# A change to a kernel

A Trainium2 kernel in Tile. Each change is traced through the code before it is run; then its result is given, and at the end why.

## The inputs

From the reference program:

~~~python
D_MODEL = 1024
BATCH = 1
SEQ = 512
DEPTH = 2
CHUNK = 64
N_META = 16
N_HEADS_A = 8
HEAD_DIM = 64
D_A = N_HEADS_A * HEAD_DIM
N_IDX_HEADS = 8
IDX_DIM = HEAD_DIM
TOPK_MAX = 256
POOL_WINDOWS = (2, 4, 8, 16)
N_POOL_GROUPS = len(POOL_WINDOWS)
D_B = D_MODEL // 2
POOL_GROUP_DIM = D_B // N_POOL_GROUPS
Q_BLOCK = 128
ROPE_THETA = 10000.0
EPS = 1e-6
NEG_INF = -1e30
IN_WIDTHS = (D_A, HEAD_DIM, HEAD_DIM, D_A, D_B, D_B, N_IDX_HEADS * IDX_DIM, IDX_DIM, N_IDX_HEADS, 2 * D_MODEL)
D_IN = sum(IN_WIDTHS)
kernel_name = 'hybrid_dsa_pool_gated_block'
_drawn_inputs = setup_inputs
def setup_inputs(seed: int = 0) -> dict:
    key = jax.random.key(seed)
    ks = jax.random.split(key, 12)
    def nrm(k, shape, scale):
        return scale * jax.random.normal(k, shape, jnp.float32)
    return {
        'x': nrm(ks[0], (BATCH, SEQ, D_MODEL), 1.0),
        'meta_tokens': nrm(ks[1], (N_META, D_MODEL), 1.0),
        'norm_gain': 1.0 + nrm(ks[2], (DEPTH, D_MODEL), 0.05),
        'w_in': nrm(ks[3], (DEPTH, D_MODEL, D_IN), D_MODEL ** -0.5),
        'q_norm_gain': 1.0 + nrm(ks[4], (DEPTH, HEAD_DIM), 0.05),
        'k_norm_gain': 1.0 + nrm(ks[5], (DEPTH, HEAD_DIM), 0.05),
        'pool_w': nrm(ks[6], (DEPTH, N_POOL_GROUPS, POOL_GROUP_DIM, POOL_GROUP_DIM), POOL_GROUP_DIM ** -0.5),
        'pool_b': nrm(ks[7], (DEPTH, D_B), 0.02),
        'pool_scale': 1.0 + nrm(ks[8], (DEPTH, D_B), 0.1),
        'w_branch_a': nrm(ks[9], (DEPTH, D_A, D_MODEL), D_A ** -0.5),
        'w_branch_b': nrm(ks[10], (DEPTH, D_B, D_MODEL), D_B ** -0.5),
        'w_out': nrm(ks[11], (DEPTH, D_MODEL, D_MODEL), D_MODEL ** -0.5),
    }
def setup_inputs(seed=0):
    import zlib
    import numpy as np
    out = dict(_drawn_inputs(seed))
    spreads = {}
    factors = {'q_norm_gain': 8.0, 'k_norm_gain': 8.0, 'pool_b': 6.016}
    for name, (base, spread) in spreads.items():
        noise = np.random.default_rng([zlib.crc32(name.encode()), seed]).standard_normal(out[name].shape)
        drawn = base * np.exp(spread * noise) if base else spread * noise
        out[name] = jnp.asarray(drawn.astype(out[name].dtype))
    for name, factor in factors.items():
        out[name] = (out[name] * factor).astype(out[name].dtype)
    return out
~~~

## The kernel

This version passes the check below. Parts that the changes do not touch are left out, as marked.

~~~python
from collections import deque
from contextlib import ExitStack
import concourse.bass as bass
import concourse.tile as tile
from concourse import mybir
from concourse._compat import with_exitstack
F32 = mybir.dt.float32
F32R = mybir.dt.float32r
AF = mybir.ActivationFunctionType
OP = mybir.AluOpType
AX = mybir.AxisListType
def mark(label):
    pass
D = 1024
KT = D // 128
T = 528
NM = 16
NH = 8
HD = 64
EPS = 1e-6
BIG = 1e30
TAKEN = -3e38
IDX_SCALE = (NH ** -0.5) * (HD ** -0.5)
TOK = [(0, 16), (16, 128), (144, 128), (272, 128), (400, 128)]
# ... lines 25 to 45 stand in the diff
    def bank(tag, dt=F32):
        return psum.tile([128, 512], dt, tag=tag, name=tag, bufs=BANKS[tag])
    def w_rows(w, c0, cols):
        return w.rearrange("(k p) e -> p k e", p=128)[:, :, c0:c0 + cols]
    chunks = []
    for l in range(2):
        wi = w_rows(w_in[l], 0, w_in.shape[2])
        chunks.append([(wi[:, :, 512:640], 0), (wi[:, :, 2688:2816], 128)])
# ... lines 54 to 60 left out
    raws, ready = {}, {}
    def w_load():
# ... lines 63 to 66 left out
        kt = chunks[c][0][0].shape[1]
        cols = 2048 // kt
        raws[c] = []
        for s in range(2):
            r = wpool.tile([128, kt // 2, cols], F32, tag="raw", name="raw", bufs=3)
            for src, o in chunks[c]:
                nc.sync.dma_start(r[:, :, o:o + src.shape[2]], src[:, s * kt // 2:(s + 1) * kt // 2, :])
            raws[c].append(r)
    prep_q = deque()
    def w_prep_enqueue():
        c = W["prep"]
        if c >= len(chunks):
            return
        W["prep"] += 1
        kt = chunks[c][0][0].shape[1]
        cols = 2048 // kt
# ... lines 83 to 108 stand in the diff
    rate = [1]
    def later(fn, n=2):
        pend.append((count[0] + n, fn))
    def pump(n=1):
        for _ in range(n):
            while fill:
                try:
                    next(fill[0])
                    break
# ... lines 118 to 144 stand in the diff
    def drain():
        while fill:
            pump()
    warm = one.tile([128, 1], F32, name="warm")
    ones = one.tile([128, 1], F32, name="ones")
    dve.memset(ones, 1.0)
    act.activation(warm, ones, AF.Exp)
# ... lines 152 to 154 left out
    xt = one.tile([128, 4, D], F32, tag="C", name="xt")
# ... lines 156 to 172 left out
    ctab = consts[:, 328:648].rearrange("p (t d) -> p t d", t=5)
    stab = consts[:, 648:968].rearrange("p (t d) -> p t d", t=5)
# ... lines 175 to 178 left out
    parT = one.tile([128, 32], F32, name="parT")
    psc = one.tile([128, 8], F32, name="psc")
    res = one.tile([128, KT, T], F32, name="res")
# ... lines 182 to 185 left out
    wab = one.tile([128, 4, NH], F32, name="wab")
    wsg = one.tile([128, 4, NH], F32, name="wsg")
    Cq = one.tile([128, 5, 64], F32, name="Cq")
    Sq = one.tile([128, 5, 64], F32, name="Sq")
# ... lines 190 to 192 left out
    def small(n, name):
        return tmp.tile([128, n], F32, tag=f"sm{n}", name=name, bufs=6)
    def tables(l):
        gk = tmp.tile([128, 64], F32, tag="gk", name="gk", bufs=1)
        gp.tensor_scalar(gk, gains[:, 1, l], -0.125, None, op0=OP.mult)
        gq = gains[:, 0, l]
        def bc(g):
            return g[:, None, :].to_broadcast([128, 5, 64])
        def sw(g):
            return g.rearrange("p (a d) -> p a d", a=2)[:, None, ::-1, :].to_broadcast([128, 5, 2, 32])
        s4 = stab.rearrange("p t (a d) -> p t a d", a=2)
        for tab, g, w in ((Ck, gk, Sk), (Cq, gq, Sq)):
            gp.tensor_tensor(tab, ctab, bc(g), op=OP.mult)
            gp.tensor_tensor(w.rearrange("p t (a d) -> p t a d", a=2), s4, sw(g), op=OP.mult)
    def inv_rms(o, i, n):
        gp.tensor_scalar(o, i, 1.0 / n, EPS, op0=OP.mult, op1=OP.add)
        gp.tensor_tensor(o, o, mhalf[:o.shape[0], :1].to_broadcast(list(o.shape)), op=OP.pow)
    HT = {}
    def norm_half(l, hf, rstd):
        a, n = (0, HB) if hf == 0 else (HB, T - HB)
        rb = bank("a")
        for t in ((0, 1, 2) if hf == 0 else (3, 4)):
            s, m = TOK[t]
            pe.transpose(rb[:, s - a:s - a + m], rstd[:m, t:t + 1].to_broadcast([m, 128]), ident[:m, :m])
# ... lines 217 to 228 stand in the diff
        o = s - hf * HB
        hi, lo = HT[hf]
        ps = bank("d")
        for k in range(KT):
            for j, (h, ww) in enumerate(((hi, w[0]), (hi, w[1]), (lo, w[0]))):
                pe.matmul(ps[:m, :256], h[:, k, o:o + m], ww[:, k, :], start=k == 0 and j == 0,
                          stop=k == KT - 1 and j == 2)
        return ps
    def dense(w, mt_, hf, o, n, rhs, kt=KT):
        ps = bank("d")
        hi, lo = rhs
        wh, wl = w
        for k in range(kt):
            lh, ll = wh[:, k, mt_ * 128:(mt_ + 1) * 128], wl[:, k, mt_ * 128:(mt_ + 1) * 128]
            for j, (a, b) in enumerate(((lh, hi), (lh, lo), (ll, hi))):
                pe.matmul(ps[:, :n], a, b[:, k, o:o + n], start=k == 0 and j == 0, stop=k == kt - 1 and j == 2)
        return ps
    def swapped(ap, h):
        return ap.rearrange("p (h a d) -> p h a d", h=h, a=2)[:, :, ::-1, :]
    def kv_post(l, t, ps):
        s, m = TOK[t]
        p2 = ps[:m, :256].rearrange("p (g c) -> p g c", g=2)[:, :, 0:64]
        sq = tmp.tile([128, 64], F32, tag="tt", name="sq", bufs=6)
        ss = small(1, "ss")
        act.activation(sq[:m], ps[:m, 0:64], AF.Square, accum_out=ss[:m])
        rk = small(1, "rk")
        inv_rms(rk[:m], ss[:m], HD)
        t1 = tmp.tile([128, HB], F32, tag="tt", name="t1", bufs=6)
        t2 = tmp.tile([128, HB], F32, tag="tt", name="t2", bufs=6)
        v1 = t1[:m, :128].rearrange("p (g d) -> p g d", g=2)
        for g, (C, S) in enumerate(((Ck, Sk), (ctab, stab))):
            dve.tensor_tensor(v1[:, g], p2[:, g], C[:m, t], op=OP.mult)
            dve.tensor_tensor(t2[:m, 64 * g:64 * g + 64].rearrange("p (a d) -> p a d", a=2),
                              p2[:, g].rearrange("p (a d) -> p a d", a=2)[:, ::-1, :],
                              S[:m, t].rearrange("p (a d) -> p a d", a=2), op=OP.mult)
        if t:
            act.activation(V[:, t - 1, :], ps[:, 64:128], AF.Copy, scale=0.5)
            act.activation(wab[:, t - 1], ps[:, 192:200], AF.Abs, scale=IDX_SCALE)
            act.activation(wsg[:, t - 1], ps[:, 192:200], AF.Sign)
        else:
            act.activation(VM, ps[:m, 64:128], AF.Copy, scale=0.5)
            def meta_values():
                rp = bank("a")
                pe.matmul(rp[:, :64], repl, VM, start=True, stop=True)
# ... lines 273 to 285 stand in the diff
                pe.transpose(tp[:, j * 128:j * 128 + m], ks[:m, j, :], identr[:m, :m])
# ... lines 287 to 299 stand in the diff
            ss = small(4, "ss4")
# ... lines 301 to 324 stand in the diff
        for hh in range(4):
            h = 4 * g + hh
            r = tmp.tile([128, 544], F32, tag="L", name="r", bufs=LB)
            for o, w in KPARTS[i]:
                ps = bank("a")
                pe.matmul(ps[:, :w], qS[:, hh, :], KI[0][:, 0, o:o + w], start=True, stop=False)
# ... lines 331 to 355 stand in the diff
            dve.tensor_scalar(SC[i], SC[i], TAKEN, BIG, op0=OP.not_equal, op1=OP.mult)
            if i == 0:
                dve.memset(SC[0][0:64, n - 64:n], BIG)
        yield
    QS = {}
    SIL = {}
    split_q = []
    def attention(ensure):
# ... lines 364 to 390 stand in the diff
                dve.tensor_scalar(pms[i][:, 2 * j + hh, :], L[hh][:, 0:16], rs[:, hh:hh + 1], None, op0=OP.mult)
            st[u] = L
        def turn(u):
            i = u // 4
            L = st[u]
            pts = []
            for b0 in range(1, i + 2, 2):
                bs = [b for b in (b0, b0 + 1) if b <= i + 1]
                tp = bank("a")
                for x_, b in enumerate(bs):
                    for p in range(2):
                        c = (2 * x_ + p) * 128
                        pe.transpose(tp[:, c:c + 128], L[p][:, TOK[b][0]:TOK[b][0] + 128], ident)
                pt = tmp.tile([128, 4, 128], F32, tag="P", name="pt", bufs=3)
                act.copy(pt[:, :2 * len(bs)], tp[:, :256 * len(bs)].rearrange("p (a c) -> p a c", c=128))
                pts.append((bs, pt))
            st[u] = pts
        def values(u):
            i, j = divmod(u, 4)
            if j == 0:
                pvs[i] = bank("v")
            for bs, pt in st.pop(u):
                for x_, b in enumerate(bs):
                    for p in range(2):
                        pe.matmul(pvs[i][64 * p:64 * p + 64, j * 128:(j + 1) * 128], V[:, b - 1, :],
                                  pt[:, 2 * x_ + p, :], start=j == 0 and b == 1, stop=False, skip_group_check=True)
        def meta_turn(i):
            tp = bank("a")
            pe.transpose(tp[:, :128], pms[i].rearrange("p h c -> p (h c)"), ident)
            pt = tmp.tile([128, 128], F32, tag="ptm", name="ptm", bufs=1)
            act.copy(pt, tp[:, :128])
            pms[i] = pt
        def meta_values(i):
# ... lines 424 to 441 stand in the diff
                    meta_turn(u // 4)
            yield
    def meta_attn(qm):
        ps = bank("a")
# ... lines 446 to 451 stand in the diff
        act.activation(lt[:, :16], ps[:, :16], AF.Exp, scale=-1.0, bias=mn, accum_out=sm)
        yield
        rs = small(1, "mrs")
        dve.reciprocal(rs, sm)
        dve.tensor_scalar(lt[:, :16], lt[:, :16], rs, None, op0=OP.mult)
        yield
# ... lines 458 to 468 stand in the diff
        yield
    ss0 = one.tile([128, 5], F32, name="ss0")
    rstd = one.tile([128, 5], F32, name="rstd0")
    dve.memset(ss0, 1.0)
    junk = one.tile([128, D], F32, tag="Ahi", name="junk")
    junk2 = one.tile([128, D], F32, tag="D", name="junk2")
    def x_half(hf):
        a, n = (0, HB) if hf == 0 else (HB, T - HB)
        ts_ = (0, 1, 2) if hf == 0 else (3, 4)
        for t in ts_:
            s, m = TOK[t]
            src = mt if t == 0 else xt[:, t - 1, :]
            if t:
                act.activation(junk[:m], src, AF.Square, accum_out=ss0[:m, t:t + 1])
            else:
                dve.scalar_tensor_tensor(junk2[:m], src, 1.0, src, op0=OP.mult, op1=OP.mult,
                                         accum_out=ss0[:m, t:t + 1])
        c = slice(0, 3) if hf == 0 else slice(3, 5)
        inv_rms(rstd[:, c], ss0[:, c], D)
        for k in range(KT):
            tp = bank("d" if k % 2 else "a")
            for t in ts_:
                s, m = TOK[t]
                src = mt if t == 0 else xt[:, t - 1, :]
                pe.transpose(tp[:, s - a:s - a + m], src[:, k * 128:(k + 1) * 128], ident[:m, :m])
            (act.copy if k % 2 else dve.tensor_copy)(res[:, k, a:a + n], tp[:, :n])
    mark("start")
    tp = bank("a")
    pe.transpose(tp[:, :32], par, ident[:32, :32])
    dve.tensor_copy(parT, tp[:, :32])
    dve.tensor_scalar(psc, parT[:, 24:32], 0.5, None, op0=OP.mult)
    w_prep_enqueue()
    x_half(0)
    flush_prep()
# ... lines 503 to 538 stand in the diff
            index_queries(t, 1, w)
            group_done()
        if l == 0:
            qm = one.tile([128, NH, 16], F32R, name="qm")
        def queries(g):
            mark(f"{l}q")
            w = chunk()
            for t in range(0 if l == 0 else 1, 5):
                if t == 0:
# ... lines 548 to 554 stand in the diff
        for c in range(2):
            w = chunk()
            for mi in range(2):
                j = 2 * c + mi
                for hf, a, n, o in halves:
# ... lines 560 to 587 stand in the diff
                j = 2 * c + mi
                u = tmp.tile([128, 544], F32, tag="L", name="u", bufs=LB)
                gp.memset(u[:, 0:16], 0.0)
                for hf, a, n, o in full:
# ... lines 592 to 610 stand in the diff
        SIL["a"] = sa
        for c in range(2):
            w = chunk()
            for mi in range(2):
                j = 2 * c + mi
                for hf, a, n, o in halves:
# ... lines 617 to 623 stand in the diff
            tables(1)
        mark(f"{l}mergeb")
        zb = one.tile([128, KT, T], F32, tag="C", name="zb")
        ta = {}
        def merge(w, j0, dst):
            for mi in range(2):
                j = j0 + mi
                if dst is None:
                    ta[j] = tmp.tile([128, T], F32, tag="B", name="ta", bufs=9)
                for hf, a, n, o in halves:
                    ps = dense(w, mi, hf, o, n, HT[hf])
                    act.activation(ta[j][:, a:a + n] if dst is None else dst[:, j, a:a + n], ps[:, :n], AF.Tanh,
                                   scale=0.5)
# ... lines 637 to 664 stand in the diff
        for c in range(2):
            w = chunk()
            for mi in range(4):
                j = 4 * c + mi
# ... lines 669 to 675 stand in the diff
        alo = one.tile([128, 4, T], F32R, tag="Alo", name="alo")
        def splits():
# ... lines 678 to 690 stand in the diff
            nn = HB if hf == 0 else T - HB
            Z[hf] = (one.tile([128, KT, nn], F32R, tag=f"h{hf}hi", name=f"z{hf}hi"),
                     one.tile([128, KT, nn], F32R, tag=f"h{hf}lo", name=f"z{hf}lo"))
        for c in range(2):
            w = chunk()
            for mi in range(4):
                j = 4 * c + mi
                for hf, a, n, o in halves:
                    ps = dense(w, mi, hf, a, n, (ahi, alo), kt=4)
                    d = ta[j][:, a:a + n]
                    dve.scalar_tensor_tensor(d, d, 1.0, ps[:, :n], op0=OP.add, op1=OP.mult)
                    dve.tensor_add(d, d, zb[:, j, a:a + n])
                    act.copy(Z[hf][0][:, j, o:o + n], d)
                    gp.tensor_sub(Z[hf][1][:, j, o:o + n], d, f(Z[hf][0][:, j, o:o + n]))
# ... lines 705 to 707 left out
        if l == 0:
            sq = tmp.tile([128, 544], F32, tag="L", name="sqs", bufs=LB)
# ... lines 710 to 712 left out
            def out_group(w, mi, j, halves):
                for hf, a, n, o in halves:
                    ps = dense(w, mi, hf, o, n, Z[hf])
                    d = res[:, j, a:a + n]
                    dve.scalar_tensor_tensor(d, ps[:, :n], 0.5, d, op0=OP.mult, op1=OP.add)
                    if j == 0:
                        act.activation(sq[:, a:a + n], d, AF.Square)
                    else:
                        t = tmp.tile([128, HB], F32, tag="tt", name="tq", bufs=6)
                        act.activation(t[:, :n], d, AF.Square)
                        gp.tensor_tensor(sq[:, a:a + n], sq[:, a:a + n], t[:, :n], op=OP.add)
# ... lines 724 to 728 left out
                    pe.matmul(sp[:m, t:t + 1], sq[:, s:s + m], ones, start=True, stop=True)
                    dve.tensor_copy(mm[:m, t:t + 1], sp[:m, t:t + 1])
                c = slice(0, 3) if hf == 0 else slice(3, 5)
                inv_rms(rstd[:, c], mm[:, c], D)
            for c in range(2):
                w = chunk()
                for mi in range(2):
# ... lines 736 to 746 stand in the diff
            hooks = {1: lambda: stats(1), 2: lambda: norm_half(1, 1, rstd)}
        else:
            for c in range(4):
                w = chunk()
                for t in range(1, 5):
                    s, m = TOK[t]
                    hf = 0 if t <= 2 else 1
                    o = s - hf * HB
                    tp = bank("a")
                    for b in range(2):
                        pe.transpose(tp[:, b * 128:(b + 1) * 128], res[:, 2 * c + b, s:s + 128], ident)
                    rt = tmp.tile([128, HB], F32, tag="tt", name="rt", bufs=6)
                    act.copy(rt[:, :256], tp[:, :256])
                    hi, lo = Z[hf]
                    ps = bank("d")
                    for k in range(KT):
                        for jj, (h, ww) in enumerate(((hi, w[0]), (hi, w[1]), (lo, w[0]))):
                            pe.matmul(ps[:, :256], h[:, k, o:o + m], ww[:, k, :], start=k == 0 and jj == 0,
                                      stop=k == KT - 1 and jj == 2)
                    ot = tmp.tile([128, HB], F32, tag="tt", name="ot", bufs=6)
                    dve.scalar_tensor_tensor(ot[:, :256], ps[:, :256], 0.5, rt[:, :256], op0=OP.mult, op1=OP.add)
# ... lines 768 to 770 left out
_OUT = (1, 512, 1024)
# ... lines 772 to 794 left out
def kernel(**inputs):
# ... lines 796 to 804 left out
    for name, a in given:
        arrays[f"in_{name}_dram"] = a
        args.append(nc.dram_tensor(f"in_{name}_dram", a.shape, mybir.dt.from_np(a.dtype), kind="ExternalInput").ap())
    args.append(nc.dram_tensor("out_0_dram", _OUT, F32, kind="ExternalOutput").ap())
# ... lines 809 to 812 left out
~~~

## The check

Each version is built for the chip and then run in the instruction-level simulator with its race detector on. The run must end, and the outputs must be finite and agree with the reference within bounds. A version can fail by a data race, a semaphore race, a deadlock, NaN or inf, wrong values, a read of memory that it has not written, or a refusal by the build. The simulator fills memory that was never written with NaN and refuses most reads of bytes that still belong to an earlier tile. Tile gives a tile its slot at its first write; tiles of one tag take their slots in the order in which the code first writes them, while other ready work may be reordered; a deadlock over slots is found when the kernel is built.

## Change 1, to the kernel above

~~~diff
--- before.py
+++ after.py
@@ -25,21 +25,46 @@
 HB = 272
 NCOL = 968
 LB = 6
-LAG = 2
-R_TOPK = 1.25
-S_TOPK = 2
-R_ATT = 1.05
+R_ATT = 1.15
+FULL = 0.95
 NK = [144, 272, 400, 528]
 KPARTS = [[(0, 272)], [(0, 272)], [(0, 400)], [(0, 272), (272, 256)]]
+class Metered:
+    def __init__(self, engine, cost):
+        self.engine, self.cost, self.us = engine, cost, 0.0
+    def __getattr__(self, name):
+        fn = getattr(self.engine, name)
+        def call(*a, **k):
+            self.us += self.cost(name, *a)
+            return fn(*a, **k)
+        return call
+def cols(ap):
+    n = 1
+    for d in ap.shape[1:]:
+        n *= d
+    return n
+def pe_cost(name, out, a, b):
+    if name == "transpose":
+        return 0.056 if a.dtype == F32R else 0.107
+    n = cols(b)
+    if a.dtype == F32R:
+        return (n if n >= 256 else 4 * n) / 2400
+    return 4 * n / 2400 / (2 if out.shape[0] <= 64 else 1)
+def dve_cost(name, out, a=None, *rest):
+    if name == "memset":
+        return 0.1
+    n = max(cols(out), cols(a))
+    return 0.1 + n * (0.00052 if name in ("tensor_copy", "tensor_scalar") else 0.00104)
 @with_exitstack
 def tile_block(ctx: ExitStack, tc: tile.TileContext, x, meta, w_in, pool_w, w_a, w_b, w_out, rows, hgain, c_tab, out):
     nc = tc.nc
-    pe, act, dve, gp = nc.tensor, nc.scalar, nc.vector, nc.gpsimd
+    act, gp = nc.scalar, nc.gpsimd
+    pe, dve = Metered(nc.tensor, pe_cost), Metered(nc.vector, dve_cost)
     one = ctx.enter_context(tc.tile_pool(name="one", bufs=1))
     wpool = ctx.enter_context(tc.tile_pool(name="wpool", bufs=2))
     tmp = ctx.enter_context(tc.tile_pool(name="tmp", bufs=2))
     psum = ctx.enter_context(tc.tile_pool(name="psum", bufs=4, space=bass.MemoryType.PSUM))
-    ctx.enter_context(tc.manual_schedule(engines={mybir.EngineType.PE}))
+    ctx.enter_context(tc.manual_schedule(engines={mybir.EngineType.PE, mybir.EngineType.DVE}))
     def f(ap):
         return ap.bitcast(F32)
     BANKS = {"d": 3, "a": 4, "v": 1}
@@ -83,26 +108,29 @@
         hi = wpool.tile([128, kt, cols], F32R, tag="whi", name="whi")
         lo = wpool.tile([128, kt, cols], F32R, tag="wlo", name="wlo")
         ready[c] = (hi, lo)
-        def step(s):
-            r = raws[c][s]
+        def high(s):
             a, b = s * kt // 2, (s + 1) * kt // 2
-            act.copy(hi[:, a:b], r)
-            dve.tensor_sub(lo[:, a:b], r, f(hi[:, a:b]))
+            act.copy(hi[:, a:b], raws[c][s])
+        def low(s):
+            a, b = s * kt // 2, (s + 1) * kt // 2
+            dve.tensor_sub(lo[:, a:b], raws[c][s], f(hi[:, a:b]))
             if s == 1:
                 del raws[c]
                 w_load()
-        prep_q.append(lambda: step(0))
-        prep_q.append(lambda: step(1))
+        def second():
+            low(0)
+            high(1)
+        prep_q.extend((lambda: high(0), second, lambda: low(1)))
     def flush_prep():
         while prep_q:
             prep_q.popleft()()
-    def chunk():
+    def chunk(ahead=True):
         flush_prep()
         c = W["use"]
         W["use"] += 1
-        w = ready.pop(c)
-        w_prep_enqueue()
-        return w
+        if ahead:
+            w_prep_enqueue()
+        return ready.pop(c)
     pend = deque()
     fill = deque()
     count = [0]
@@ -118,27 +146,32 @@
                 except StopIteration:
                     fill.popleft()
     credit = [0.0]
-    anchors = deque()
-    def last_dve():
-        for ins in reversed(nc.cur_bb.bb.instructions):
-            if ins.engine == mybir.EngineType.DVE:
-                return ins
+    sel = deque()
+    spare, seen = [0.0], [0.0, 0.0]
     def group_done():
         count[0] += 1
-        anchors.append(last_dve())
-        if len(anchors) > LAG + 1:
-            anchors.popleft()
-        if prep_q:
-            prep_q.popleft()()
         due = [p for p in pend if p[0] <= count[0]]
         for p in due:
             pend.remove(p)
         for p in due:
             p[1]()
+        if prep_q:
+            prep_q.popleft()()
         credit[0] += rate[0]
         n = int(credit[0])
         credit[0] -= n
         pump(n)
+        spare[0] += FULL * (pe.us - seen[0]) - (dve.us - seen[1])
+        spare[0] = min(spare[0], 3.0)
+        seen[0], seen[1] = pe.us, dve.us
+        while spare[0] > 0 and sel:
+            before = dve.us
+            try:
+                next(sel[0])
+            except StopIteration:
+                sel.popleft()
+            spare[0] -= dve.us - before
+        seen[1] = dve.us
     def flush():
         while pend:
             pend.popleft()[1]()
@@ -217,12 +250,16 @@
         hi = one.tile([128, KT, n], F32R, tag=f"h{hf}hi", name=f"h{hf}hi")
         lo = one.tile([128, KT, n], F32R, tag=f"h{hf}lo", name=f"h{hf}lo")
         HT[hf] = (hi, lo)
-        for k in range(KT):
-            t = tmp.tile([128, HB], F32, tag="tt", name="t", bufs=6)
-            dve.scalar_tensor_tensor(t[:, :n], res[:, k, a:a + n], parT[:, l * 8 + k:l * 8 + k + 1], rb[:, :n],
-                                     op0=OP.mult, op1=OP.mult)
-            act.copy(hi[:, k], t[:, :n])
-            (gp if k % 2 else dve).tensor_sub(lo[:, k], t[:, :n], f(hi[:, k]))
+        ts_ = {}
+        for k in range(KT + 1):
+            if k < KT:
+                t = ts_[k] = tmp.tile([128, HB], F32, tag="tt", name="t", bufs=6)
+                dve.scalar_tensor_tensor(t[:, :n], res[:, k, a:a + n], parT[:, l * 8 + k:l * 8 + k + 1], rb[:, :n],
+                                         op0=OP.mult, op1=OP.mult)
+                act.copy(hi[:, k], t[:, :n])
+            if k:
+                t = ts_.pop(k - 1)
+                (dve if k % 2 else gp).tensor_sub(lo[:, k - 1], t[:, :n], f(hi[:, k - 1]))
     def tok_group(t, w):
         s, m = TOK[t]
         hf = 0 if t <= 2 else 1
@@ -273,13 +310,15 @@
                 for h in range(NH):
                     dve.tensor_scalar(BV[:, h // 2, h % 2, :], rp[:, :64], hmask[:, h:h + 1], None, op0=OP.mult)
             later(meta_values, 3)
-        dve.tensor_add(t1[:m, :128], t1[:m, :128], t2[:m, :128])
-        dve.tensor_scalar(t1[:m, :64], t1[:m, :64], rk[:m], None, op0=OP.mult)
+        gp.tensor_tensor(t1[:m, :128], t1[:m, :128], t2[:m, :128], op=OP.add)
         ks = tmp.tile([128, 4, 128], F32R, tag="P", name="ks", bufs=3)
         k4 = ks[:m].rearrange("p (g a) (b d) -> p g a b d", g=2, b=2)
         b1 = v1[:, :, None, :].to_broadcast([m, 2, 2, 64])
-        act.copy(k4[:, :, 0], b1)
-        dve.tensor_sub(k4[:, :, 1], b1, f(k4[:, :, 0]))
+        def second():
+            dve.tensor_scalar(t1[:m, :64], t1[:m, :64], rk[:m], None, op0=OP.mult)
+            act.copy(k4[:, :, 0], b1)
+        def third():
+            dve.tensor_sub(k4[:, :, 1], b1, f(k4[:, :, 0]))
         def trans():
             tp = bank("a", F32R)
             for j in range(4):
@@ -287,13 +326,19 @@
             t4 = f(tp).rearrange("p (g j c) -> p g j c", g=2, j=2)
             act.copy(KK[:, :, s:s + m], t4[:, 0, :, :m])
             act.copy(KI[0][:, :, s:s + m], t4[:, 1, :, :m])
-        later(trans, 4)
+        later(second, 1)
+        later(third, 2)
+        later(trans, 3)
     def q_post(t, ps, normed, dst):
         s, m = TOK[t]
         p3 = ps[:m, :256].rearrange("p (h d) -> p h d", h=4)
         t1 = tmp.tile([128, HB], F32, tag="tt", name="t1", bufs=6)
         t2 = tmp.tile([128, HB], F32, tag="tt", name="t2", bufs=6)
         v1 = t1[:m, :256].rearrange("p (h d) -> p h d", h=4)
+        C, S = (Cq[:m, t], Sq[:m, t]) if normed else (ctab[:m, t], stab[:m, t])
+        dve.tensor_tensor(v1, p3, C[:, None, :].to_broadcast([m, 4, 64]), op=OP.mult)
+        dve.tensor_tensor(t2[:m, :256].rearrange("p (h a d) -> p h a d", h=4, a=2), swapped(ps[:m, :256], 4),
+                          S.rearrange("p (a d) -> p a d", a=2)[:, None, :, :].to_broadcast([m, 4, 2, 32]), op=OP.mult)
         if normed:
             sq = tmp.tile([128, HB], F32, tag="tt", name="sq", bufs=6)
             act.activation(sq[:m, :256], ps[:m, :256], AF.Square)
@@ -301,24 +346,22 @@
             dve.tensor_reduce(ss[:m], sq[:m, :256].rearrange("p (h d) -> p h d", h=4), axis=AX.X, op=OP.add)
             rq = small(4, "rq")
             inv_rms(rq[:m], ss[:m], HD)
-            C, S = Cq[:m, t], Sq[:m, t]
-        else:
-            C, S = ctab[:m, t], stab[:m, t]
-        dve.tensor_tensor(v1, p3, C[:, None, :].to_broadcast([m, 4, 64]), op=OP.mult)
-        dve.tensor_tensor(t2[:m, :256].rearrange("p (h a d) -> p h a d", h=4, a=2), swapped(ps[:m, :256], 4),
-                          S.rearrange("p (a d) -> p a d", a=2)[:, None, :, :].to_broadcast([m, 4, 2, 32]), op=OP.mult)
         gp.tensor_tensor(t1[:m, :256], t1[:m, :256], t2[:m, :256], op=OP.add)
-        if normed:
-            dve.tensor_tensor(v1, v1, rq[:m, :, None].to_broadcast([m, 4, 64]), op=OP.mult)
         qs = tmp.tile([128, 4, 128], F32R, tag="P", name="qs", bufs=3)
-        act.copy(qs[:m, :, 0:64], v1)
-        dve.tensor_sub(qs[:m, :, 64:128], v1, f(qs[:m, :, 0:64]))
+        def second():
+            if normed:
+                dve.tensor_tensor(v1, v1, rq[:m, :, None].to_broadcast([m, 4, 64]), op=OP.mult)
+            act.copy(qs[:m, :, 0:64], v1)
+        def third():
+            dve.tensor_sub(qs[:m, :, 64:128], v1, f(qs[:m, :, 0:64]))
         def trans():
             tp = bank("a", F32R)
             for h in range(4):
                 pe.transpose(tp[:, h * 128:h * 128 + m], qs[:m, h, :], identr[:m, :m])
             act.copy(dst, f(tp).rearrange("p (h c) -> p h c", h=4)[:, :, :m])
-        later(trans, 4)
+        later(second, 1)
+        later(third, 2)
+        later(trans, 3)
     SC = {}
     def index_steps(i, g, qS):
         n = NK[i]
@@ -331,25 +374,28 @@
                 pe.matmul(ps[:, :w], qS[:, hh, :], KI[0][:, 1, o:o + w], start=False, stop=True)
                 e = min(w, n - o)
                 act.activation(r[:, o:o + e], ps[:, :e], AF.Relu, scale=wab[:, i, h:h + 1])
-            if h == 0:
-                SC[i] = tmp.tile([128, n], F32, tag=f"sc{i}", name=f"sc{i}", bufs=1)
-                dve.tensor_scalar(SC[i], r[:, :n], wsg[:, i, 0:1], 0.0, op0=OP.mult, op1=OP.add)
-            else:
-                dve.scalar_tensor_tensor(SC[i], r[:, :n], wsg[:, i, h:h + 1], SC[i], op0=OP.mult, op1=OP.add)
+            later(lambda h=h, r=r: accumulate(i, h, r), 1)
             yield
-        if g == 1:
+    def accumulate(i, h, r):
+        n = NK[i]
+        if h == 0:
+            SC[i] = tmp.tile([128, n], F32, tag=f"sc{i}", name=f"sc{i}", bufs=1)
+            dve.tensor_scalar(SC[i], r[:, :n], wsg[:, i, 0:1], 0.0, op0=OP.mult, op1=OP.add)
+        else:
+            dve.scalar_tensor_tensor(SC[i], r[:, :n], wsg[:, i, h:h + 1], SC[i], op0=OP.mult, op1=OP.add)
+        if h == NH - 1:
             dve.memset(SC[i][0:64, n - 64:n], -BIG)
+            if i % 2:
+                sel.append(topk_steps([i - 1, i]))
     def topk_steps(tiles):
         for rnd in range(16):
             m8 = {}
             for i in tiles:
                 m8[i] = small(8, "m8")
-                with tc.issue_after(anchors[0]):
-                    dve.max(m8[i], SC[i])
+                dve.max(m8[i], SC[i])
             yield
             for i in tiles:
-                with tc.issue_after(anchors[0]):
-                    dve.match_replace(SC[i], m8[i], SC[i], TAKEN)
+                dve.match_replace(SC[i], m8[i], SC[i], TAKEN)
             yield
         for i in tiles:
             n = NK[i]
@@ -364,27 +410,39 @@
         st, pvs, pms = {}, {}, {}
         def logits(u):
             i, j = divmod(u, 4)
-            n = NK[i]
-            mn, sm, rs = small(2, "mn"), small(2, "sm"), small(2, "rs")
             if j == 0:
                 ensure(i)
                 pms[i] = tmp.tile([128, NH, 16], F32, tag="pm", name="pm")
-            L = []
+            st[u] = []
             for hh in range(2):
                 h = 2 * j + hh
                 qS = QS[i, h // 4][:, h % 4, :]
-                lt = tmp.tile([128, 544], F32, tag="L", name="lt", bufs=LB)
-                L.append(lt)
                 for pi, (o, w) in enumerate(KPARTS[i]):
                     ps = bank("a")
                     pe.matmul(ps[:, :w], qS, KK[:, 0, o:o + w], start=True, stop=False)
                     pe.matmul(ps[:, :w], qS, KK[:, 1, o:o + w], start=False, stop=True)
-                    e = min(w, n - o)
-                    dve.tensor_tensor_reduce(lt[:, o:o + e], ps[:, :e], SC[i][:, o:o + e], 1.0,
-                                             3e38 if pi == 0 else mn[:, hh:hh + 1], op0=OP.add, op1=OP.min,
-                                             accum_out=mn[:, hh:hh + 1])
-                act.activation(lt[:, :n], lt[:, :n], AF.Exp, scale=-1.0, bias=mn[:, hh:hh + 1],
+                    st[u].append((hh, pi, o, w, ps))
+        def soft(u):
+            i, j = divmod(u, 4)
+            n = NK[i]
+            mn, sm = small(2, "mn"), small(2, "sm")
+            L = {}
+            for hh, pi, o, w, ps in st[u]:
+                if pi == 0:
+                    L[hh] = tmp.tile([128, 544], F32, tag="L", name="lt", bufs=LB)
+                e = min(w, n - o)
+                dve.tensor_tensor_reduce(L[hh][:, o:o + e], ps[:, :e], SC[i][:, o:o + e], 1.0,
+                                         3e38 if pi == 0 else mn[:, hh:hh + 1], op0=OP.add, op1=OP.min,
+                                         accum_out=mn[:, hh:hh + 1])
+            for hh in range(2):
+                act.activation(L[hh][:, :n], L[hh][:, :n], AF.Exp, scale=-1.0, bias=mn[:, hh:hh + 1],
                                accum_out=sm[:, hh:hh + 1])
+            st[u] = L, sm
+        def scale(u):
+            i, j = divmod(u, 4)
+            n = NK[i]
+            L, sm = st[u]
+            rs = small(2, "rs")
             dve.reciprocal(rs, sm)
             for hh in range(2):
                 act.activation(L[hh][:, 16:n], L[hh][:, 16:n], AF.Copy, scale=rs[:, hh:hh + 1])
@@ -424,18 +482,25 @@
             for j in range(4):
                 pe.matmul(pvs[i][:, j * 128:(j + 1) * 128], BV[:, j].rearrange("p a d -> p (a d)"), pms[i],
                           start=False, stop=True, skip_group_check=True)
+        def gated(i):
             s = TOK[i + 1][0]
             dst = SIL["a"][:, :, s:s + 128]
             dve.tensor_tensor(dst, pvs[i].rearrange("p (a c) -> p a c", a=4), dst, op=OP.mult)
             split_q.append((s, 128))
-        for u in range(-2, 17):
-            if u + 2 < 16:
-                logits(u + 2)
+        for u in range(-1, 17):
+            if u + 1 < 16:
+                logits(u + 1)
+            if 0 <= u < 16:
+                scale(u)
             if u >= 1:
                 values(u - 1)
                 if u % 4 == 0:
                     meta_values(u // 4 - 1)
             yield
+            if u + 1 < 16:
+                soft(u + 1)
+            if u >= 1 and u % 4 == 0:
+                gated(u // 4 - 1)
             if 0 <= u < 16:
                 turn(u)
                 if u % 4 == 3:
@@ -446,6 +511,7 @@
         q = qm.rearrange("p h c -> p (h c)")
         pe.matmul(ps[:, :16], q, KK[:, 0, 0:16], start=True, stop=False)
         pe.matmul(ps[:, :16], q, KK[:, 1, 0:16], start=False, stop=True)
+        yield
         mn, sm = small(1, "mmn"), small(1, "msm")
         lt = tmp.tile([128, 544], F32, tag="L", name="lt", bufs=LB)
         dve.tensor_reduce(mn, ps[:, :16], axis=AX.X, op=OP.min)
@@ -458,11 +524,12 @@
         tp = bank("a")
         pe.transpose(tp[:16, :128], lt[:, :16], ident)
         pt = tmp.tile([128, 4, 2, 16], F32, tag="P", name="pt", bufs=3)
-        dve.tensor_copy(pt[:16], tp[:16, :128].rearrange("p (a b c) -> p a b c", a=4, b=2))
+        act.copy(pt[:16], tp[:16, :128].rearrange("p (a b c) -> p a b c", a=4, b=2))
         yield
         pv = bank("v")
         for p in range(2):
             pe.matmul(pv[64 * p:64 * p + 64, :64], VM, pt[:16, :, p, :], start=True, stop=True)
+        yield
         dst = SIL["a"][:, :, 0:16]
         dve.tensor_tensor(dst, pv[:, :64].rearrange("p (a c) -> p a c", a=4), dst, op=OP.mult)
         split_q.append((0, 16))
@@ -503,36 +570,34 @@
     norm_half(0, 0, rstd)
     def second_half():
         x_half(1)
-        tables(0)
         norm_half(0, 1, rstd)
-    hooks = {2: second_half}
+    hooks = {1: lambda: tables(0), 2: second_half}
     for l in range(2):
         full = [(0, 0, HB, 0), (1, HB, T - HB, 0)]
         halves = full if l == 0 else [(0, 16, HB - 16, 16), (1, HB, T - HB, 0)]
         mark(f"{l}kv")
         wk = chunk()
         flush_prep()
-        w = chunk()
+        w = chunk(ahead=False)
         KI[0] = one.tile([128, 2, T], F32R, tag="C", name="KI")
         rate[0] = 3
-        held = []
         def index_queries(t, g, w):
             qi = tmp.tile([128, 4, 128], F32R, tag="B", name="qi", bufs=9)
-            q_post(t, tok_group(t, w), False, qi)
-            later(lambda: fill.append(index_steps(t - 1, g, qi)), 5)
+            ps = tok_group(t, w)
+            later(lambda: q_post(t, ps, False, qi), 1)
+            later(lambda: fill.append(index_steps(t - 1, g, qi)), 6)
         for e, (what, t) in enumerate((("k", 0), ("k", 1), ("k", 2), ("q", 1), ("q", 2), ("k", 3), ("k", 4),
                                        ("q", 3), ("q", 4))):
             if e in hooks:
                 hooks[e]()
             if what == "k":
-                held.append((t, tok_group(t, wk)))
-                if l or t >= 2:
-                    for tt, ps in held:
-                        kv_post(l, tt, ps)
-                    held.clear()
+                ps = tok_group(t, wk)
+                later(lambda t=t, ps=ps: kv_post(l, t, ps), 2 - t if l == 0 and t < 2 else 1)
             else:
                 index_queries(t, 0, w)
             group_done()
+            if e == 6:
+                w_prep_enqueue()
         mark(f"{l}qidx")
         w = chunk()
         for t in range(1, 5):
@@ -548,7 +613,8 @@
                     dst = qm[:, 4 * g:4 * g + 4, :]
                 else:
                     dst = QS[t - 1, g] = tmp.tile([128, 4, 128], F32R, tag="B", name="qq", bufs=9)
-                q_post(t, tok_group(t, w), True, dst)
+                ps = tok_group(t, w)
+                later(lambda t=t, ps=ps, dst=dst: q_post(t, ps, True, dst), 1)
                 group_done()
         mark(f"{l}gate_b")
         sb = one.tile([128, 4, T], F32, tag="D", name="silb")
@@ -560,28 +626,37 @@
                     ps = dense(w, mi, hf, o, n, HT[hf])
                     th = tmp.tile([128, HB], F32, tag="tt", name="th", bufs=6)
                     act.activation(th[:, :n], ps[:, :n], AF.Tanh, scale=0.5)
-                    dve.scalar_tensor_tensor(sb[:, j, a:a + n], th[:, :n], 1.0, ps[:, :n], op0=OP.add, op1=OP.mult)
+                    later(lambda th=th, ps=ps, j=j, a=a, n=n: dve.scalar_tensor_tensor(
+                        sb[:, j, a:a + n], th[:, :n], 1.0, ps[:, :n], op0=OP.add, op1=OP.mult), 1)
                     group_done()
         mark(f"{l}u_b")
         pw = one.tile([128, 4, 128], F32, tag="pw", name="pw")
         nc.sync.dma_start(pw, pool_w[l].rearrange("g c d -> c g d"))
         mhi = one.tile([128, 4, T], F32R, tag="Ahi", name="mhi")
         mlo = one.tile([128, 4, T], F32R, tag="Alo", name="mlo")
+        def finish(j, u, cur):
+            dve.scalar_tensor_tensor(cur[:, 16:544], cur[:, 16:544], 1.0 / (2 << j), u[:, 16:544], op0=OP.mult,
+                                     op1=OP.subtract)
         def mix(j, u, pj, l=l, pw=pw, sb=sb, mhi=mhi, mlo=mlo, halves=halves):
+            b = parT[:, 16 + 4 * l + j:17 + 4 * l + j]
+            s = psc[:, 4 * l + j:4 * l + j + 1]
+            pss = []
             for hf, a, n, o in halves:
                 ps = bank("a")
                 pe.matmul(ps[:, :n], pw[:, j, :], pj[:, 16 + a:16 + a + n], start=True, stop=True)
-                b = parT[:, 16 + 4 * l + j:17 + 4 * l + j]
-                s = psc[:, 4 * l + j:4 * l + j + 1]
-                d = sb[:, j, a:a + n]
-                dve.scalar_tensor_tensor(d, ps[:, :n], b, d, op0=OP.add, op1=OP.mult)
-                act.activation(mhi[:, j, a:a + n], d, AF.Copy, scale=s)
-                dve.scalar_tensor_tensor(mlo[:, j, a:a + n], d, s, f(mhi[:, j, a:a + n]), op0=OP.mult,
-                                         op1=OP.subtract)
+                pss.append(ps)
+            def second():
+                for (hf, a, n, o), ps in zip(halves, pss):
+                    d = sb[:, j, a:a + n]
+                    dve.scalar_tensor_tensor(d, ps[:, :n], b, d, op0=OP.add, op1=OP.mult)
+                    act.activation(mhi[:, j, a:a + n], d, AF.Copy, scale=s)
+            def third():
+                for hf, a, n, o in halves:
+                    dve.scalar_tensor_tensor(mlo[:, j, a:a + n], sb[:, j, a:a + n], s, f(mhi[:, j, a:a + n]),
+                                             op0=OP.mult, op1=OP.subtract)
+            later(second, 1)
+            later(third, 2)
         drain()
-        rate[0] = R_TOPK
-        fill.append(topk_steps([0, 1]))
-        fill.append(topk_steps([2, 3]))
         for c in (1, 0):
             w = chunk()
             for mi in (1, 0):
@@ -592,19 +667,17 @@
                     ps = dense(w, mi, hf, o, n, HT[hf])
                     act.copy(u[:, 16 + a:16 + a + n], ps[:, :n])
                     group_done()
-                cur, spare = u, None
+                cur, other = u, None
                 for e in range(j + 1):
                     d = 1 << e
                     lo_ = 2 * d - 1
-                    nxt = spare if spare is not None else tmp.tile([128, 544], F32, tag="L", name="us", bufs=LB)
+                    nxt = other if other is not None else tmp.tile([128, 544], F32, tag="L", name="us", bufs=LB)
                     gp.tensor_tensor(nxt[:, lo_:544], cur[:, lo_:544], cur[:, lo_ - d:544 - d], op=OP.add)
-                    spare = cur if cur is not u else None
+                    other = cur if cur is not u else None
                     cur = nxt
-                wnd = float(2 << j)
                 gp.tensor_tensor(cur[:, 16:32], cur[:, 16:32], rect[:, j, :], op=OP.mult)
-                dve.scalar_tensor_tensor(cur[:, 16:544], cur[:, 16:544], 1.0 / wnd, u[:, 16:544], op0=OP.mult,
-                                         op1=OP.subtract)
-                later(lambda j=j, u=u, cur=cur: mix(j, u, cur), 4)
+                later(lambda j=j, u=u, cur=cur: finish(j, u, cur), 2 + j // 2)
+                later(lambda j=j, u=u, cur=cur: mix(j, u, cur), 3 + j // 2)
         queries(0)
         mark(f"{l}gate_a")
         sa = one.tile([128, 4, T], F32, tag="D", name="sila")
@@ -617,7 +690,8 @@
                     ps = dense(w, mi, hf, o, n, HT[hf])
                     th = tmp.tile([128, HB], F32, tag="tt", name="th", bufs=6)
                     act.activation(th[:, :n], ps[:, :n], AF.Tanh, scale=0.5)
-                    dve.scalar_tensor_tensor(sa[:, j, a:a + n], th[:, :n], 1.0, ps[:, :n], op0=OP.add, op1=OP.mult)
+                    later(lambda th=th, ps=ps, j=j, a=a, n=n: dve.scalar_tensor_tensor(
+                        sa[:, j, a:a + n], th[:, :n], 1.0, ps[:, :n], op0=OP.add, op1=OP.mult), 1)
                     group_done()
         queries(1)
         if l == 0:
@@ -637,28 +711,17 @@
                     group_done()
         w = chunk()
         merge(w, 0, zb)
-        sel = list(fill)
-        fill.clear()
-        def both():
-            def select(n):
-                while n and sel:
+        def attend():
+            if l == 0:
+                yield from meta_attn(qm)
+            def ensure(i):
+                while len(sel) > (1 if i < 2 else 0):
                     try:
                         next(sel[0])
-                        n -= 1
                     except StopIteration:
-                        sel.pop(0)
-            if l == 0:
-                yield from meta_attn(qm)
-            part = 0.0
-            def ensure(i):
-                while len(sel) > (1 if i < 2 else 0):
-                    select(1)
-            for _ in attention(ensure):
-                part += S_TOPK
-                select(int(part))
-                part -= int(part)
-                yield
-        fill.append(both())
+                        sel.popleft()
+            yield from attention(ensure)
+        fill.append(attend())
         rate[0] = R_ATT
         for c in range(1, 4):
             merge(chunk(), 2 * c, zb)
@@ -669,7 +732,8 @@
                 for hf, a, n, o in halves:
                     ps = dense(w, mi, hf, a, n, (mhi, mlo), kt=4)
                     d = zb[:, j, a:a + n]
-                    dve.scalar_tensor_tensor(d, d, 1.0, ps[:, :n], op0=OP.add, op1=OP.mult)
+                    later(lambda d=d, ps=ps, n=n: dve.scalar_tensor_tensor(d, d, 1.0, ps[:, :n], op0=OP.add,
+                                                                           op1=OP.mult), 1)
                     if hf:
                         group_done()
         ahi = one.tile([128, 4, T], F32R, tag="Ahi", name="ahi")
@@ -678,13 +742,14 @@
             while split_q:
                 a, n = split_q.pop(0)
                 act.copy(ahi[:, :, a:a + n], sa[:, :, a:a + n])
-                dve.tensor_sub(alo[:, :, a:a + n], sa[:, :, a:a + n], f(ahi[:, :, a:a + n]))
+                later(lambda a=a, n=n: dve.tensor_sub(alo[:, :, a:a + n], sa[:, :, a:a + n], f(ahi[:, :, a:a + n])), 1)
         mark(f"{l}mergea")
         for c in range(4):
             merge(chunk(), 2 * c, None)
             splits()
         drain()
         splits()
+        flush()
         mark(f"{l}y_a")
         Z = {}
         for hf, a, n, o in halves:
@@ -736,11 +801,13 @@
                     out_group(w, mi, 2 * c + mi, halves)
             w2 = chunk()
             flush_prep()
-            w3 = chunk()
+            w3 = chunk(ahead=False)
             for hs in (halves[:1], halves[1:]):
                 for c, w in ((2, w2), (3, w3)):
                     for mi in range(2):
                         out_group(w, mi, 2 * c + mi, hs)
+                    if c == 2 and hs[0][0] == 1:
+                        w_prep_enqueue()
                 if hs[0][0] == 0:
                     later(lambda: stats(0), 1)
                     later(lambda: norm_half(1, 0, rstd), 2)
~~~

### Trace

1. The hunks in order.
- Constants and `Metered`: wraps pe and dve; DVE joins PE in `manual_schedule`, so both keep code order.
- Weight prep: three steps (high, low+high, low) on tags whi, wlo, raw; `chunk(ahead=False)` added.
- `group_done`: due work first, then prep, pump, then `sel` paid from `spare`; anchors dropped.
- `norm_half`: the subtraction lags one k (tag tt).
- `kv_post`, `q_post`: second, third and trans deferred (tt, P, sm1, sm4, bank a).
- `index_steps`: `accumulate` deferred; top-k queued in `sel`.
- Attention: logits, soft, scale and gated split (banks a and v, tags L, sm2).
- meta_attn, kv order, gates, finish/mix, `attend`, y_b, splits, out: deferrals and yields.

2. Deadlock criterion. PE and DVE are in code order, and tiles of one tag are first written in code order. If, at each first write in code order, the earlier live tiles of that tag (last use written later) number below `bufs`, the earliest unfinished instruction can always proceed. Slots are taken from those that are free. So each deferral needs a liveness count.

3. `Metered`. `self.cost(name, *a)` needs three positional operands on PE; every printed matmul and transpose gives out, a, b. On DVE, `memset` returns before `cols(a)`, so 1.0 is never measured; `dve.max` does not disturb the builtin `max` in `dve_cost`. The local `cols` in `w_prep_enqueue` does not reach the module function. The `u` loop renames its variable to `other`, so the closure `spare` is untouched. Calls in left-out lines cannot be seen.

4. Weights, whi with 2 slots. `wk = chunk()` uses 0 and queues 1, which is flushed; `chunk(ahead=False)` uses 1 and queues nothing. At `if e == 6: w_prep_enqueue()` the last `tok_group(4, wk)` is already written, so chunk 2's `high(0)` finds wk's matmuls earlier in PE order. In the out phase w2 and w3 are live, and the enqueue comes after w2's last group (`c == 2 and hs[0][0] == 1`). `ready.pop(c)` after the enqueue pops its own index. `low(1)` is the last reader before `del raws[c]`. Never three live.

5. kv timing, layer 0, counting from 0. kv_post(0) is due at 2, kv_post(1) at 1+1=2; `tables(0)` runs at e=1, before either, so Ck and Sk exist. Tag tt at count 2: sq, t1, t2 twice, 6 of 6. Does `norm_half(0, 1)` at e=2 jam, since t1_0 and t1_1 live until third at 4? Those hold two; norm_half needs two at once, t(k) and t(k-1): four. At 3: two t1 plus three of kv_post(2): five. Clear.

Tag P: ks0 and ks1 first written at 3, ks2 at 4; at 5 trans0 and trans1 precede the first qs in `pend`. At most three. The steady state also has trans before the new second, because trans was appended earlier. Bank d: ps of t=0 and t=1 are read at 2, before x_half takes d banks.

6. Keys before index queries. k2: kv_post at 3, trans at 6. q1 (e=3) enters fill at 3+6=9; its own trans is at 7. k3 trans at 9, q3 enters at 13; k4 trans at 10, q4 at 14. Every KI column read is written earlier. g=1 tiles enter at 15 to 18.

Does `drain()` leave r tiles piling up, since `accumulate` needs a group_done? At rate 3, step totals are 3, 6, 8 by count 11, none at 12, then 11, 14, 17, 20, 23, 26, 29, 32 at count 20. gate_b ends at 21, when the last accumulates run. drain finds fill already empty. L holds three r per pump, the last three being accumulated earlier. `sel.append` at i=1 follows tile 0's last accumulate, since fill is first in, first out.

7. u_b, tag L of 6. j=3: u, A, B, leaving u3 and cur3. j=2 peaks at u3, cur3, u2, A, B = 5. finish3 at 5, mix3 at 6. j=1's chain has u2, cur2, u1, A, B = 5; j=0's u makes 5, and its chain fewer. finish always precedes mix by one count.

Bank a: mix2 at 8 holds two; mix1, due at 9, was appended at 6, ahead of second2 appended at 8. So four are live, exactly `"a": 4`; second2 follows with no a bank between, and q_post takes none. It fits.

Tag D: sb's last reader is third of j=0, five counts after the loop ends (3, then 2). With layer 1's four query groups this coincides with gate_a's first group, count c+5. third was appended at c+3, and sa's first `scalar_tensor_tensor` after c+4, so third goes first on DVE. Closed by the pend order.

8. Deferrals of n=1 made just before `group_done` run inside it, so `th`, ps and q_post close at once; Cq is read by q_post itself before `tables(1)`. y_b holds two d banks of three until `if hf: group_done()`.

9. Attention. For i=3, logits takes 2 parts × 2 heads = four a banks and keeps them across a yield. Who takes a meanwhile? scale, values and meta_values do not; `turn(u)` comes after `soft(u+1)`. queries(1)'s last trans is due three counts on, and merge(w,0) supplies four groups before `fill.append(attend())`. Mix is long over, and y_b and merge use d. Four of four, no fifth.

Bank v: gated(0) is written in iteration 4 after its yield; `values(4)`, the new bank, in iteration 5. meta_attn's pv is read by DVE before attention starts. L: soft(u+1) finds two live, making four. `L` is a dict keyed 0 and 1, as turn's `L[p]` needs; `st[u]` goes list, pair, dict, pts in that order. pt: at most two.

`ensure(i)` reduces sel to one or zero generators before SC is read by soft, so the masks are finished.

10. Tag B of 9. At mergea's start 20 groups × 1.15, about 23 steps, have run; six were meta_attn, about 17 attention. QS tiles are freed at steps 3, 7, 11, 15, so four are live. ta[0] makes five; by ta[3] about step 24, two QS plus four. Within nine. Layer 1 is earlier still.

11. splits: act.copy now, subtraction deferred; `flush()` after the last splits writes every alo piece before y_a reads. norm_half's new loop assigns k-1 even to dve as before. kv_post's add on gp touches SBUF only, and the Trainium skill's PSUM page bars GpSimd from PSUM alone. meta pt via `act.copy` reads PSUM, which that page allows ScalarE.

12. Weighing. No liveness count made here exceeds its slots and no value changes order. The riskiest new access is the four a banks held over a yield, closed by soft(u+1) preceding turn(u); next is mix1 meeting mix2 at four. The residual risk is unseen lines and slot handling. The forecast is a pass.

Verdict before the run: it passes the check (chance of passing: 82 in 100).

### Result

The version passed the check.

## Why change 1 passed

A near version deadlocked:

~~~text
DeadlockException: Deadlock detected!
Tile pw_6474 (needed by I-6475, InstDMACopy from kernel.py::633) is waiting for a slot of tag 'pw' (without tag= or offset=, a tile's tag is its name) of pool 'one' (bufs=1); all of that tag's slots are held by pw_1410.
Tile whi_226 (needed by I-254, InstTensorCopy from kernel.py::113) is waiting for a slot of tag 'whi' (without tag= or offset=, a tile's tag is its name) of pool 'wpool' (bufs=2); all of that tag's slots are held by whi_123, whi_216.
[cut]
~~~

From that version to this one:

~~~diff
--- before.py
+++ after.py
@@ -125,11 +125,11 @@
         while prep_q:
             prep_q.popleft()()
-    def chunk():
+    def chunk(ahead=True):
         flush_prep()
         c = W["use"]
         W["use"] += 1
-        w = ready.pop(c)
-        w_prep_enqueue()
-        return w
+        if ahead:
+            w_prep_enqueue()
+        return ready.pop(c)
     pend = deque()
     fill = deque()
@@ -571,7 +571,6 @@
     def second_half():
         x_half(1)
-        tables(0)
         norm_half(0, 1, rstd)
-    hooks = {2: second_half}
+    hooks = {1: lambda: tables(0), 2: second_half}
     for l in range(2):
         full = [(0, 0, HB, 0), (1, HB, T - HB, 0)]
@@ -580,5 +579,5 @@
         wk = chunk()
         flush_prep()
-        w = chunk()
+        w = chunk(ahead=False)
         KI[0] = one.tile([128, 2, T], F32R, tag="C", name="KI")
         rate[0] = 3
@@ -598,4 +597,6 @@
                 index_queries(t, 0, w)
             group_done()
+            if e == 6:
+                w_prep_enqueue()
         mark(f"{l}qidx")
         w = chunk()
@@ -801,9 +802,11 @@
             w2 = chunk()
             flush_prep()
-            w3 = chunk()
+            w3 = chunk(ahead=False)
             for hs in (halves[:1], halves[1:]):
                 for c, w in ((2, w2), (3, w3)):
                     for mi in range(2):
                         out_group(w, mi, 2 * c + mi, hs)
+                    if c == 2 and hs[0][0] == 1:
+                        w_prep_enqueue()
                 if hs[0][0] == 0:
                     later(lambda: stats(0), 1)
~~~

The deciding rule, from the code and the task's terms: tiles of a tag get slots in code order at first write, and with `manual_schedule(engines={mybir.EngineType.PE, mybir.EngineType.DVE})` DVE also keeps code order. `whi` has 2 slots (`bufs=2` of `wpool`).

Most fragile place: `wk` and `w` both live in the kv phase. The near version called `w = chunk()`, so chunk 2's prep was queued at once. `high(0)` went out at the group of e=0, and `low(0)` on DVE at e=1. That copy needs a third `whi` slot, the message's whi_226 against whi_123 and whi_216 (likely `wk` and `w`). `wk` is released only after `tok_group(4, wk)` at e=6, whose `HT[1]` comes from `norm_half(0, 1, rstd)` at e=2. Its DVE work stands behind `low(0)`: a cycle. The pw_6474 line likely only follows from it.

Here `chunk(ahead=False)` and `if e == 6: w_prep_enqueue()` put the third tile after `wk`'s last matmul. The w2/w3 edit guards the same pattern later; the near run does not show it separately. In the first kernel DVE was not manual, so a waiting `tensor_sub` could be passed by other ready DVE work.

On a chip. No chip run of this version is shown, and a pass in the simulator leaves that open.

The trace in hindsight. Step 4 decided it: chunk 2's `high(0)` comes after `wk`'s last matmul, and never three `whi` tiles are live.

Step 10 also holds on a recount: the attention loop yields twice per `u`, so `logits(k)` runs at attention step 2k+1 and the QS tiles end at steps 3, 7, 11, 15, 19, 23, 27 and 31. After 17 attention steps four are live, and two are left at `ta[3]`.

Recounted and right: 6 of 6 in `tt`, 32 index steps at count 20, five `L` tiles, four `a` banks. Step 3 noted that left-out lines cannot be seen. The pass settles for the build the doubts on unseen lines and slots.

To carry over. When a change puts a second engine into manual order, check each prefetch that takes one slot more than the tag has: its consumer on that engine must come, in code order, after everything on that engine that the last reader of the held slot depends on, directly or not, or the tag needs another slot.
